# A change to a kernel

A Trainium2 kernel in raw Bass. Each change is traced through the code before it is run; then its result is given, and at the end why.

## The inputs

From the reference program:

~~~python
D_MODEL = 1024
BATCH = 1
SEQ = 512
DEPTH = 1
DEC_BATCH = 8
DEC_SEQ = 4
PAST_LEN = 4096
PAGE_SIZE = 128
EPS = 1e-6
CONV_W = 4
RG_WIDTH = D_MODEL
RG_BLOCKS = 8
RG_BLOCK_W = RG_WIDTH // RG_BLOCKS
RG_C = 8.0
SSD_INNER = 2 * D_MODEL
SSD_HEADDIM = 64
SSD_HEADS = SSD_INNER // SSD_HEADDIM
SSD_GROUPS = 4
SSD_STATE = 128
SSD_GN = SSD_GROUPS * SSD_STATE
SSD_CONV_DIM = SSD_INNER + 2 * SSD_GN
SSD_CHUNK = 128
PEER_HEADS = 8
PEER_NKEYS = 128
PEER_EXPERTS = PEER_NKEYS * PEER_NKEYS
PEER_KEY_DIM = 256
PEER_HALF = PEER_KEY_DIM // 2
PEER_TOPK = 16
PEER_BLOCK = 128
IN_SIZES = (RG_WIDTH, RG_WIDTH, SSD_INNER, SSD_CONV_DIM, SSD_HEADS, 2 * D_MODEL)
IN_WIDTH = sum(IN_SIZES)
IN_SPLITS = [int(v) for v in np.cumsum(IN_SIZES)[:-1]]
kernel_name = 'hawk_ssd_peer_hybrid_step'
~~~

The reference program's inputs, by name, type and shape:

~~~text
x_prompt: float32 [1, 512, 1024]
x_sample: float32 [8, 4, 1024]
state_rg_h: float32 [1, 8, 1024]
state_rg_conv: float32 [1, 8, 3, 1024]
state_ssd_h: float32 [1, 8, 32, 64, 128]
state_ssd_conv: float32 [1, 8, 3, 3072]
norm_mix: float32 [1, 1024]
w_in: float32 [1, 1024, 9248]
rg_conv_w: float32 [1, 4, 1024]
rg_conv_b: float32 [1, 1024]
rg_wa: float32 [1, 8, 128, 128]
rg_ba: float32 [1, 1024]
rg_wx: float32 [1, 8, 128, 128]
rg_bx: float32 [1, 1024]
rg_lam: float32 [1, 1024]
w_rg_out: float32 [1, 1024, 1024]
ssd_conv_w: float32 [1, 4, 3072]
ssd_conv_b: float32 [1, 3072]
ssd_dt_bias: float32 [1, 32]
ssd_a_log: float32 [1, 32]
ssd_d: float32 [1, 32]
ssd_norm: float32 [1, 2048]
w_ssd_out: float32 [1, 2048, 1024]
w_out: float32 [1, 1024, 1024]
norm_ffn: float32 [1, 1024]
peer_wq: float32 [1, 1024, 2048]
peer_keys: float32 [1, 8, 2, 128, 128]
peer_u: float32 [1, 16384, 1024]
peer_v: float32 [1, 16384, 1024]
norm_final: float32 [1024]
~~~

## The kernel

This version passes the check below. Parts that the changes do not touch are left out, as marked.

~~~python
from contextlib import ExitStack
import numpy as np
import concourse.bass as bass
from concourse import mybir
F32 = mybir.dt.float32
F32R = mybir.dt.float32r
U32 = mybir.dt.uint32
ALU = mybir.AluOpType
ACT = mybir.ActivationFunctionType
AX_X = mybir.AxisListType.X
P = 128
D_MODEL = 1024
SEQ = 512
DEC_B, DEC_L = 8, 4
DEC = DEC_B * DEC_L
TOK = SEQ + DEC
# ... lines 17 to 20 left out
KT = D_MODEL // P
INNER = 2 * D_MODEL
NH, HD, NG, NST = 32, 64, 4, 128
HPG = NH // NG
XB = INNER // P
CONVB = XB + 2 * NG
RGB = D_MODEL // P
CH = 128
NCH = SEQ // CH
TILES = NCH + 1
PH, NKEYS, TOPK = 8, 128, 16
HS = 2 * PH
ROW = 2 * D_MODEL
NEG = -1e30
LOWEST = -3e38
GELU_C = 0.044715
GELU_S = float(np.sqrt(2.0 / np.pi))
RINGW = 4
U_XBC, U_GB, U_Z, U_SO, U_RG, U_GA, U_WO, U_WQ, UNITS = 0, 24, 32, 48, 64, 80, 96, 104, 120
O_XBC, O_Z, O_SO, O_RG, O_GA, O_WO, O_WQ = 0, 24, 40, 48, 64, 80, 88
SAMP0 = PAD + TOK
# ... lines 42 to 51 stand in the diff
PCOL, NPAR = {}, 0
for _n, _w in _PARAMS:
    PCOL[_n] = (NPAR, _w)
# ... lines 55 to 61 left out
class Chain:
    def __init__(self, eng, sem):
        self.eng, self.sem, self.base, self.k, self.it, self.per = eng, sem, 0, 0, None, 0
# ... lines 65 to 68 left out
    def step(self, ins):
        ins.then_inc(self.sem, 1)
        self.k += 1
    def wait(self):
        self.eng.wait_ge(self.sem, self.value())
    def link(self, ins):
        self.step(ins)
        self.wait()
    def enter(self, it, per):
        self.base += self.k
        self.k, self.it, self.per = 0, it, per
    def leave(self, n):
        assert self.k == self.per, f"steps in a pass: {self.k}, not {self.per}"
        self.base += n * self.per
        self.k, self.it = 0, None
def hybrid_layer(nc, a):
    with ExitStack() as ctx:
        def sb(name, shape, dt=F32):
            return ctx.enter_context(nc.sbuf_tensor("s_" + name, shape, dt))
        def sem(name):
            return ctx.enter_context(nc.semaphore(name))
        ps = ctx.enter_context(nc.psum_tensor("ps", [P, 8, 512], F32))
        WORK = 16448
# ... lines 92 to 97 left out
        R1 = region("r1", 2 * KT * TOK)
        R2 = region("r2", CONVB * TOK)
        R3 = region("r3", (RINGW + 2) * KT * P)
        R4 = region("r4", WORK)
        h0 = sb("h0", [P, 2, INNER])
        def view(region, at, *shape):
            v = region[:, at:at + int(np.prod(shape))]
            if len(shape) == 2:
                return v.rearrange("p (a b) -> p a b", b=shape[1])
            if len(shape) == 3:
                return v.rearrange("p (a b c) -> p a b c", b=shape[1], c=shape[2])
            return v
        def places(region, start, end, **shapes):
            out, at = {}, start
            for name, shape in shapes.items():
                out[name] = view(region, at, *shape)
                at += int(np.prod(shape))
            assert at <= end, (at, end)
            return out
        X = view(R1, 0, KT, TOK)
        HN = view(R1, KT * TOK, KT, TOK)
        wring = view(R3, 0, RINGW, KT, P)
        whi = view(R3, RINGW * KT * P, 2, KT, P)
        XBC = view(R2, 0, CONVB, TOK)
        M = XBC[:, XB:XB + KT, :]
        R = XBC[:, 0:KT, :]
# ... lines 124 to 131 stand in the diff
        sq, cb, acc, rs, gate, yf, ssq, tt = w.values()
        w = places(R4, LOW2, WORK, sp1=(168,), sp2=(168,), sp3=(168,), sp4=(168,), dt_row=(TOK,))
        sp1, sp2, sp3, sp4, dt_row = w.values()
        x2b = view(R4, WORK - 2 * TOK, 2, TOK)
# ... lines 136 to 139 left out
        w = places(R4, 0, KT * TOK, tr=(TOK,), ti=(TOK,), a=(TOK,), q=(TOK,), h=(TOK,), g3=(TOK,))
        rg_tr, rg_ti, rg_a, rg_q, rg_h, rg_g3 = w.values()
        rg_g, rg_g2 = gate, yf
        w = places(R4, 0, WORK, xdt=(INNER,), xs2=(INNER,), xd=(2, XB * CH), hT=(INNER,), bt=(NG * NST,),
# ... lines 144 to 158 stand in the diff
        wax = sb("wax", [P, 2, 2, P])
        hist = sb("hist", [P, CONVB + RGB, DEC_B, PAD])
        rgh0 = sb("rgh0", [P, RGB, DEC_B])
        hist_p = sb("hist_p", [P, CONVB + RGB, PAD])
# ... lines 163 to 168 left out
        epst = sb("epst", [P, 1])
        fss = sb("fss", [P, 2 * TILES])
        tk_v, tk_i, tk_if = sb("tk_v", [P, 2, TOPK]), sb("tk_i", [P, 2, TOPK], U32), sb("tk_if", [P, 2, TOPK])
        tk_fv, tk_fi = sb("tk_fv", [P, TOPK]), sb("tk_fi", [P, TOPK], U32)
# ... lines 173 to 181 stand in the diff
        def pcol(name, i, k=None):
            if k is None:
                return pc(name).unsqueeze(2)[:, i, :]
            return pc(name).rearrange("p (b k) -> p b k", k=CONV_W)[:, i, k:k + 1]
        def cc(name, n=P):
            o, m = CCOL[name]
            return con[0:n, o:o + m]
        ident, tri, ones = cc("ident"), cc("tri"), cc("ones")
        def first_pass(i):
# ... lines 191 to 199 stand in the diff
            return ps[:, 2 * p:2 * p + 2, 0:HALF]
        def bc(v, n):
            return v.unsqueeze(2).to_broadcast([v.shape[0], v.shape[1], n])
# ... lines 203 to 211 left out
        w_hi, w_lo, unit_done = (sem(n) for n in ("w_hi", "w_lo", "unit_done"))
# ... lines 213 to 216 left out
        xn_ready, hn_hi, hn_ready, set_ready = (sem(n) for n in ("xn_ready", "hn_hi", "hn_ready", "set_ready"))
# ... lines 218 to 230 left out
        h0_in, h0_out = [sem("h0_in0"), sem("h0_in1")], [sem("h0_out0"), sem("h0_out1")]
        yg_ready, yg_sq, ssq_ready, yf_ready = (sem(n) for n in ("yg_ready", "yg_squared", "ssq_ready", "yf_ready"))
        y_hi, y_gated, m_ready = (sem(n) for n in ("y_hi", "y_gated", "m_ready"))
        wax_ready, ax_mm, rg_ri, rg_at, rg_arg = (sem(n) for n in ("wax_ready", "ax_mm", "rg_ri", "rg_at", "rg_arg"))
        rg_root, rg_scanned, g_in, g_u, g_th = (sem(n) for n in ("rg_root", "rg_scanned", "g_in", "g_u", "g_th"))
# ... lines 236 to 247 stand in the diff
        def _(sp):
            sp.dma_start(con[:], a["consts"]).then_inc(ld_c, 16)
            for i in range(4):
                sp.dma_start(X[:, 2 * i:2 * i + 2, :], a["x"][:, 2 * i:2 * i + 2, :]).then_inc(ld_xp[i], 16)
            sp.dma_start(par[:], a["params"]).then_inc(ld_c, 16)
            sp.dma_start(wdt, a["wdt"]).then_inc(ld_s, 16)
            for j in range(RINGW):
                sp.dma_start(wring[:, j], a["wstream"][j]).then_inc(w_full[j], 16)
            sp.dma_start(hist[:], a["hist"]).then_inc(ld_s, 16)
            sp.dma_start(rgh0[:], a["rgh0"]).then_inc(ld_s, 16)
            def refill(i):
                for j in range(RINGW):
                    sp.wait_ge(unit_done, (i - 1) * RINGW + (j + 1))
                    sp.dma_start(wring[:, j], a["wstream"][i * RINGW + j]).then_inc(w_full[j], 16)
            with sp.Fori(1, U_WO // RINGW + 1) as i:
                refill(i)
            sp.wait_ge(unit_done, U_WO)
            sp.dma_start(X, a["x"]).then_inc(ld_x, 16)
            with sp.Fori(U_WO // RINGW + 1, UNITS // RINGW) as i:
                refill(i)
            sp.wait_ge(state_kept, CONVB + RGB)
            sp.wait_ge(r_ready, RGB)
            sp.dma_start(a["hist_s"], hist[:].rearrange("p n b l -> p n (b l)")).then_inc(stored, 16)
# ... lines 271 to 288 stand in the diff
            def unit(u, slot, p, rhs, start=True, stop=True, blocks=None):
                pe.wait_ge(w_lo, u + 1)
                w_high, w_low, (x_high, x_low) = whi[:, slot % 2], wring[:, slot], rhs
                for k in range(KT):
                    if blocks is not None:
                        pe.wait_ge(blocks[0], blocks[1] + k + 1)
                    for t, (wp, xp) in enumerate(((w_high, x_high), (w_high, x_low), (w_low, x_high))):
                        for h in range(2):
                            last = pe.matmul(ps[:, 2 * p + h, 0:HALF], fr(wp[:, k, :]),
                                             fr(xp[:, k, h * HALF:(h + 1) * HALF]),
                                             start=start and k == 0 and t == 0, stop=stop and k == KT - 1 and t == 2)
                last.then_inc(unit_done, 1)
# ... lines 301 to 327 left out
            hn_parts = (HN, X)
            for k in range(KT):
                pe.wait_ge(hn_ready, k + 1)
# ... lines 331 to 549 left out
            def turn(b):
# ... lines 551 to 556 left out
                pe.transpose(ps[0:DEC, 5, 0:P], x2b[:, p, SEQ:TOK], ident).then_inc(x2t_mm, 1)
# ... lines 558 to 566 left out
                    row_squares(b - 2)
            turn(KT - 1)
# ... lines 569 to 621 stand in the diff
            def root(src, dst, scale, done):
                act.activation(dst, src, ACT.Sqrt, bias=epst[:, 0:1], scale=scale).then_inc(done, 1)
            def high(u, slot, fills):
                act.wait_ge(w_full[slot], fills * 16)
                act.activation(fr(whi[:, slot % 2]), wring[:, slot], ACT.Copy).then_inc(w_hi, 1)
            def done(i, u0, c):
                act.wait_ge(unit_done, i * RINGW + (u0 + c + 1))
            def done_and_next(i, u0, c):
                done(i, u0, c)
                after_next(i, u0, c)
# ... lines 632 to 635 left out
            def normalised_high(count):
                for k in range(KT):
                    act.wait_ge(xn_ready, count * KT + k + 1)
                    act.activation(fr(HN[:, k, :]), X[:, k, :], ACT.Copy).then_inc(hn_hi, 1)
            for i in range(4):
                act.wait_ge(ld_xp[i], 16)
                act.activation(sq[:, 2 * i:2 * i + 2, :], X[:, 2 * i:2 * i + 2, :], ACT.Square).then_inc(sq_ready, 1)
            for j in range(2):
                act.dma_start(h0[:, j, :], a["sample_h_in"][j]).then_inc(h0_in[j], 16)
# ... lines 645 to 651 left out
            act.activation(halves(dt_row[0:NH, :]), ps[0:NH, 6:8, 0:HALF], ACT.Copy).then_inc(dtt_ready, 1)
            def to_conv(n, p, banks, frees, first=False):
# ... lines 654 to 657 left out
                act.activation(seqs(cb[:, p, :])[:, :, PAD:SEQW],
                               ps[:, 2 * banks + 1, SEQ - HALF:HALF].rearrange("p (b l) -> p b l", l=DEC_L),
                               ACT.Copy).then_inc(out_free[frees], 1)
            def silu_out(n, p):
                act.wait_ge(conv_done, n + 1)
                act.activation(XBC[:, n, :], acc[:, p, 0:TOK], ACT.Silu).then_inc(xbc_ready, 1)
# ... lines 664 to 776 left out
            def rg_block(i, j, first=False):
# ... lines 778 to 797 left out
                act.activation(rg_q, rg_tr, ACT.Tanh, scale=cab, bias=cab).then_inc(rg_at, 1)
                act.wait_ge(g_u, b + 1)
                act.activation(rg_g2[:, j, :], rg_g3, ACT.Tanh, scale=GELU_S).then_inc(g_th, 1)
                act.wait_ge(rg_arg, b + 1)
                act.activation(rg_q, tt[:, 0, :], ACT.Sqrt, scale=-0.25).then_inc(rg_root, 1)
            act.wait_ge(y_gated, XB)
# ... lines 804 to 809 left out
            with act.Fori(0, KT // 2) as i:
                for j in range(2):
                    done_and_next(i, U_GA, 2 * j)
                    act.wait_ge(m_ready, i * 2 + (j + KT))
                    act.activation(halves(gate[:, 0, :]), outb(0), ACT.Tanh, scale=0.5).then_inc(out_free[0], 1)
# ... lines 815 to 817 left out
            for b in range(KT):
# ... lines 819 to 821 left out
                act.activation(X[:, b, :], x2b[:, p, :], ACT.Copy).then_inc(out_free[p], 1)
                act.activation(sq2[b], x2b[:, p, :], ACT.Square).then_inc(sq_ready, 1)
                act.wait_ge(x2t_mm, b + 1)
                act.activation(X2T[:, 0:NCH, b * P:(b + 1) * P], ps[:, 4, :].rearrange("p (t d) -> p t d", d=P),
                               ACT.Copy).then_inc(x2t_ready, 1)
                act.activation(X2T[0:DEC, NCH, b * P:(b + 1) * P], ps[0:DEC, 5, 0:P], ACT.Copy).then_inc(x2t_ready, 1)
            act.dma_start(rows, a["rows"]).then_inc(ld_rows, 16)
            act.wait_ge(out_free[1], O_WQ // 2)
# ... lines 830 to 905 stand in the diff
            ch.step(pool.memset(fss[:], 0.0))
            ch.step(pool.memset(cb[:, :, 0:PAD], 0.0))
# ... lines 908 to 1008 left out
            pool.wait_ge(unit_done, U_WO)
            pool.memset(X2T[:, NCH, :], 0.0).then_inc(set_ready, 1)
            lows(U_WO, U_WQ)
# ... lines 1012 to 1036 stand in the diff
            def normalise(count):
                gain = "norm_mix" if count == 1 else "norm_ffn"
                dve.wait_ge(root_ready, 1 if count == 1 else 3)
                ch.link(dve.reciprocal(rs, rs))
                for k in range(KT + 1):
# ... lines 1042 to 1044 left out
                    if k:
                        dve.wait_ge(hn_hi, (count - 1) * KT + k)
                        dve.tensor_tensor(fr(X[:, k - 1, :]), X[:, k - 1, :], fr(HN[:, k - 1, :]),
                                          ALU.subtract).then_inc(hn_ready, 1)
# ... lines 1049 to 1069 left out
            ch.wait()
# ... lines 1071 to 1298 left out
            with dve.Fori(0, KT) as b:
                ch.enter(b, 2)
                dve.wait_ge(out_free[0], b + (O_GA // 2 + 1))
                dve.wait_ge(unit_done, b * 2 + (U_GA + 2))
                dve.scalar_tensor_tensor(out=halves(tt[:, 0, :]), in0=halves(gate[:, 0, :]), scalar=1.0, in1=outb(1),
                                         op0=ALU.add, op1=ALU.mult).then_inc(out_free[1], 1)
# ... lines 1305 to 1312 left out
            for b in range(KT):
                p = b % 2
                dve.wait_ge(unit_done, U_WO + b + 1)
# ... lines 1316 to 1319 left out
                dve.scalar_tensor_tensor(out=halves(x2b[:, p, :]), in0=outb(p), scalar=0.5, in1=halves(X[:, b, :]),
                                         op0=ALU.mult, op1=ALU.add).then_inc(x2_ready, 1)
            normalise(2)
            dve.wait_ge(ss_root, 1)
            dve.wait_ge(ld_rows, 16)
# ... lines 1325 to 1337 stand in the diff
                apart()
                ch.link(dve.max(vals[:, 0:8], src))
                apart()
                ch.step(dve.max_index(idxs[:, 0:8], vals[:, 0:8], src))
                ch.link(dve.match_replace(src2, vals[:, 0:8], src, LOWEST))
                apart()
# ... lines 1344 to 1358 stand in the diff
                ch.link(dve.tensor_tensor(tk_eq, bc(tk_abf[:].rearrange("p s k -> p (s k)"), TOPK),
                                          bc1(cc("iota"), 2 * TOPK), ALU.is_equal))
                for s in range(2):
                    ev = tk_eq[:, s * TOPK:(s + 1) * TOPK, :]
# ... lines 1363 to 1436 stand in the diff
def _chan(v):
    v = np.asarray(v)
# ... lines 1439 to 1458 left out
def kernel(**inputs):
# ... lines 1460 to 1465 left out
    rgx, rgg, z, xbc, dt, ga, gb = (w_in[:, cuts[i]:cuts[i + 1]] for i in range(7))
    b1 = {k: _blocks(v, KT)[:, 0] for k, v in dict(
        rgx=rgx, rgg=rgg, z=z, xbc=xbc, ga=ga, gb=gb, rgo=g["w_rg_out"][0], wo=g["w_out"][0], wq=g["peer_wq"][0]).items()}
# ... lines 1469 to 1476 stand in the diff
        "wax": np.stack([g["rg_wa"][0], g["rg_wx"][0]], 1).transpose(2, 0, 1, 3),
        "keys": g["peer_keys"][0].reshape(HS, NKEYS, P).transpose(2, 0, 1),
        "hist": np.concatenate([_chan(g["state_ssd_conv"][0]), _chan(g["state_rg_conv"][0])], 1),
# ... lines 1480 to 1486 stand in the diff
        "ssd_d": _chan(np.repeat(g["ssd_d"][0], HD)),
        "conv_w": _chan(g["ssd_conv_w"][0]), "conv_b": _chan(g["ssd_conv_b"][0]),
# ... lines 1489 to 1517 left out
~~~

## The check

Each version is built for the chip and then run in the instruction-level simulator with its race detector on. The run must end, and the outputs must be finite and agree with the reference within bounds. A version can fail by a data race, a semaphore race, a deadlock, NaN or inf, wrong values, a read of memory that it has not written, or a refusal by the build. The simulator fills memory that was never written with NaN and refuses most reads of bytes that still belong to an earlier tile. The race detector takes semaphore waits and drains, with what follows from them, as order. Queue order serves between TensorE's matmuls and transposes, except in the row-tile case below; on another engine it does not order a compute instruction's write after an earlier compute instruction's read, whatever the distance. It also counts as data races, when nothing orders them, two engines on one PSUM bank and 32-partition quadrant, reads included; two matmuls from different row tiles of one tiling mode into one bank and quadrant; and two Pool instructions in which different Q7 cores both read or both write the same 16 partitions, the cores being counted from each operand's start partition. A wait on an engine's compute instruction covers its earlier compute instructions. Most reads of SBUF or PSUM bytes last written under another tensor's name are refused, padding included.

## Change 1, to the kernel above

~~~diff
--- before.py
+++ after.py
@@ -42,10 +42,11 @@
 SEQW = PAD + DEC_L
 CBW = SAMP0 + DEC_B * SEQW
 CONVN = CBW - PAD
-ITERS = NCH * 4 + 1
+GT = 32
+GROUPS = NCH * 4 + 1
 SLOTS = 2 * TOPK
 RING = 8
-GROUP = 2
+ZW = GT * GT + GT
 _PARAMS = [("norm_mix", KT), ("norm_ffn", KT), ("ssd_norm", XB), ("ssd_d", XB), ("conv_w", CONVB * CONV_W),
            ("conv_b", CONVB), ("rg_conv_w", RGB * CONV_W), ("rg_conv_b", RGB), ("rg_ba", RGB), ("rg_bx", RGB),
            ("rg_lam", RGB), ("dt_bias", NH), ("a_log", NH)]
@@ -124,8 +125,9 @@
         wax_all = view(R2, KT * TOK, RGB, 2, P)
         keys = view(R2, 2 * KT * TOK - HS * NKEYS, HS, NKEYS)
         X2T = view(R2, 0, TILES, D_MODEL)
-        scs = R2[:, XB * TOK:XB * TOK + HS * NKEYS]
-        rows = view(R2, XB * TOK + HS * NKEYS, 2, D_MODEL)
+        ZB = view(R2, XB * TOK, 2, ZW)
+        rows = view(R2, XB * TOK + 2 * ZW, 2, D_MODEL)
+        evac, squares = view(R2, 2 * KT * TOK - HS * NKEYS, 2, 512), R2[:, 2 * KT * TOK - D_MODEL:2 * KT * TOK]
         LOW2 = WORK - KT * TOK
         w = places(R4, 0, LOW2, sq=(KT, TOK), cb=(2, CBW), acc=(2, CBW), rs=(TOK,), gate=(2, TOK),
                    yf=(2, TOK), ssq=(TOK,), t=(2, TOK))
@@ -144,15 +146,16 @@
                    cbs=(NG, CH), seg=(2, 512), dec=(2, 512), wgt=(2, 512), eas=(512,), yt=(512,))
         xdt, xs2, xd, hT, bt, cbs, seg, dec, wgt, eas, yt = w.values()
         bm = seg
-        w = places(R4, 0, WORK - 2 * TOK, SC=(ITERS, 512), H2T=(TILES, D_MODEL), tb=(D_MODEL,))
-        SC, H2T, tb = w.values()
-        h2s, qs = tb, x2b
-        w = places(R2, TILES * D_MODEL, 2 * KT * TOK - HS * NKEYS, s=(2, NKEYS), s2=(2, NKEYS), c=(TOPK * TOPK,),
+        w = places(R4, 0, WORK - 4 * TOK, SC=(GROUPS, 4 * NKEYS), H2T=(TILES, D_MODEL))
+        SC, H2T = w.values()
+        qs = view(R4, WORK - 4 * TOK, 4, TOK)
+        w = places(R2, TILES * D_MODEL, 2 * KT * TOK - HS * NKEYS, s2=(2, NKEYS), c=(TOPK * TOPK,),
                    c2=(TOPK * TOPK,), eq=(2 * TOPK, TOPK))
-        tk_s, tk_s2, tk_c, tk_c2, tk_eq = w.values()
-        ring = [h0[:, i, :] for i in range(2)] + [R1[:, i * ROW:(i + 1) * ROW] for i in range(3)] \
-            + [R3[:, i * ROW:(i + 1) * ROW] for i in range(3)]
-        diag = view(R1, 3 * ROW, 4, P)
+        tk_s2, tk_c, tk_c2, tk_eq = w.values()
+        tbg = h0[:, 0, :].rearrange("p (a b) -> p a b", b=D_MODEL)
+        spare = [h0[:, 1, i * D_MODEL:(i + 1) * D_MODEL] for i in range(2)] \
+            + [R1[:, i * D_MODEL:(i + 1) * D_MODEL] for i in range(8)] + [R3[:, i * D_MODEL:(i + 1) * D_MODEL] for i in range(6)]
+        uring, vring = spare[0:RING], spare[RING:2 * RING]
         par, con = sb("par", [P, NPAR]), sb("con", [P, NCON])
         wdt_all = region("wdt", 2 * KT * NH)
         wdt, wdt_hi = view(wdt_all, 0, KT, NH), view(wdt_all, KT * NH, KT, NH)
@@ -173,9 +176,11 @@
         tk_ab, tk_abf = sb("tk_ab", [P, 2, TOPK], U32), sb("tk_abf", [P, 2, TOPK])
         tk_sel = sb("tk_sel", [P, 2, TOPK])
         tk_nm, tk_e, tk_sum, tk_r = sb("tk_nm", [P, 1]), sb("tk_e", [P, TOPK]), sb("tk_sum", [P, 1]), sb("tk_r", [P, 1])
-        gidx, gw = sb("gidx", [P, 2, TOPK], U32), sb("gw", [P, 2, TOPK])
-        act_z, slot_w = sb("act_z", [P, 2, TOPK]), sb("slot_w", [P, 2, TOPK])
-        g1, g3, gth = sb("g1", [P, GROUP]), sb("g3", [P, GROUP]), sb("gth", [P, GROUP])
+        gidx, gw = sb("gidx", [P, 2, SLOTS], U32), sb("gw", [P, 2, SLOTS])
+        gidxT = sb("gidxT", [P, 3, GT], U32)
+        act_z = sb("act_z", [P, SLOTS])
+        g1, g3, gth = sb("g1", [P, SLOTS]), sb("g3", [P, SLOTS]), sb("gth", [P, SLOTS])
+        slot_w, slot_wT = g1, g3
         def pc(name):
             o, n = PCOL[name]
             return par[:, o:o + n]
@@ -191,9 +196,6 @@
             return isinstance(i, int) and i == 0
         def tokens(k, c):
             return XBC[:, k, c * CH:(c + 1) * CH if c < NCH else TOK]
-        def halfway(half):
-            n = TOPK // GROUP // 2
-            return range(half * n, (half + 1) * n)
         def halves(v):
             return v.rearrange("p (h t) -> p h t", h=2)
         def outb(p):
@@ -236,12 +238,12 @@
         r_ready = sem("r_ready")
         x2_ready, x2t_mm, x2t_ready, ss_ready = (sem(n) for n in ("x2_ready", "x2t_mm", "x2t_ready", "ss_ready"))
         ss_root = sem("ss_root")
-        q_ready, sc_mm, sc_ready, sc_moved = (sem(n) for n in ("q_ready", "sc_mm", "sc_ready", "sc_moved"))
-        h2t_ready, h2s_moved = (sem(n) for n in ("h2t_ready", "h2s_moved"))
-        fv_ready, ex_ready, idx_ready, gl_in = (sem(n) for n in ("fv_ready", "ex_ready", "idx_ready", "gl_in"))
-        gl_th, w_ready, diag_ready, slot_free = (sem(n) for n in ("gl_th", "w_ready", "diag_ready", "slot_free"))
-        flushed = sem("flushed")
-        gath = [sem(f"gathered{i}") for i in range(RING)]
+        q_ready, sc_mm, sc_ready, h2t_ready = (sem(n) for n in ("q_ready", "sc_mm", "sc_ready", "h2t_ready"))
+        tb_full = [sem("tb_full0"), sem("tb_full1")]
+        fv_ready, ex_ready, idx_ready, idxT_ready = (sem(n) for n in ("fv_ready", "ex_ready", "idx_ready", "idxT_ready"))
+        gl_in, gl_th, w_ready, zb_set = (sem(n) for n in ("gl_in", "gl_th", "w_ready", "zb_set"))
+        u_free, v_free, evac_done, flushed = (sem(n) for n in ("u_free", "v_free", "evac_done", "flushed"))
+        u_in, v_in = [sem(f"u_in{i}") for i in range(RING)], [sem(f"v_in{i}") for i in range(RING)]
         fin_mm, fin_ready, stored = (sem(n) for n in ("fin_mm", "fin_ready", "stored"))
         block = ctx.enter_context(nc.Block())
         @block.sync
@@ -271,18 +273,24 @@
             sp.dma_start(a["hist_p"], hist_p[:]).then_inc(stored, 16)
             sp.dma_start(a["rgho"], rgho[:]).then_inc(stored, 16)
             sp.wait_ge(h2t_ready, 1)
-            for q in range(4):
-                sp.dma_start(H2T[32 * q:32 * q + DEC, TILES - 1, :], h2s[0:DEC, :]).then_inc(h2s_moved, 16)
-            sp.wait_ge(sc_ready, HS)
-            for q in range(4):
-                sp.dma_start(SC[32 * q:32 * q + DEC, ITERS - 1, :],
-                             scs[0:DEC, 512 * q:512 * (q + 1)]).then_inc(sc_moved, 16)
-            for i in range(TILES):
+            for j in range(2):
+                sp.wait_ge(h0_out[j], 16 * DEC_B // 2)
+            def store(i):
                 sp.wait_ge(fin_ready, i + 1)
                 if i < NCH:
                     sp.dma_start(a["y_prompt"][i * CH:(i + 1) * CH, :], X2T[:, i, :]).then_inc(stored, 16)
                 else:
                     sp.dma_start(a["y_sample"], X2T[0:DEC, i, :]).then_inc(stored, 16)
+            for g in range(GROUPS):
+                if g >= 2:
+                    sp.wait_ge(u_free, (g - 1) * SLOTS)
+                t0 = GT * (g % 4)
+                for q in range(4):
+                    sp.dma_start(tbg[GT * q:GT * (q + 1), g % 2, :], H2T[t0:t0 + GT, g // 4, :]).then_inc(tb_full[g % 2], 16)
+                if g >= 7 and g % 4 == 3:
+                    store((g - 7) // 4)
+            store(NCH - 1)
+            store(NCH)
             sp.wait_ge(stored, 16 * (3 + TILES))
         @block.tensor
         def _(pe):
@@ -569,53 +577,58 @@
             row_squares(KT - 2)
             row_squares(KT - 1)
             pe.wait_ge(ld_late, 32)
-            def scores(q, p, first=False):
-                pe.wait_ge(q_ready, q + 1)
-                if not first:
-                    pe.wait_ge(sc_ready, q - 1)
-                for i in range(NCH):
-                    pe.matmul(ps[:, 4 + p, i * CH:(i + 1) * CH], qs[:, p, i * CH:(i + 1) * CH], keys[:, q, :],
-                              start=True, stop=True)
-                pe.matmul(ps[0:DEC, 6 + p, 0:NKEYS], qs[:, p, SEQ:TOK], keys[:, q, :],
-                          start=True, stop=True).then_inc(sc_mm, 1)
-            def query(i, j, first=False):
-                if not first:
-                    pe.wait_ge(q_ready, i * RINGW + (j - 1))
-                unit(i * RINGW + (U_WQ + j), j, j % 2, hn_parts, blocks=(hn_ready, KT) if first and j == 0 else None)
+            def scores(i):
+                pe.wait_ge(q_ready, 4 * (i + 1))
+                if i:
+                    pe.wait_ge(sc_ready, i)
+                for g in range(GROUPS):
+                    for q in range(4):
+                        hs = (2 * q + i // 2) * 2 + i % 2
+                        out = ps[GT * q:GT * (q + 1), 4 + g // 4, (g % 4) * NKEYS:(g % 4 + 1) * NKEYS] if g < GROUPS - 1 \
+                            else ps[GT * q:GT * (q + 1), i, 512 - NKEYS:512]
+                        last = pe.matmul(out, qs[:, q, GT * g:GT * (g + 1)], keys[:, hs, :], start=True, stop=True)
+                last.then_inc(sc_mm, 1)
             pe.wait_ge(out_free[0], O_WQ // 2)
             pe.wait_ge(out_free[1], O_WQ // 2)
-            query(0, 0, True)
-            query(0, 1, True)
-            scores(0, 0, True)
-            query(0, 2)
-            scores(1, 1, True)
-            query(0, 3)
-            scores(2, 0)
-            with pe.Fori(1, HS // RINGW) as i:
+            for i in range(HS // RINGW):
                 for j in range(RINGW):
-                    query(i, j)
-                    scores(i * RINGW + (j - 1), (j - 1) % 2)
-            scores(HS - 1, 1)
-            def experts(it):
-                if isinstance(it, int):
-                    pe.wait_ge(q_ready, HS)
-                else:
-                    pe.wait_ge(flushed, it)
-                for s in range(SLOTS):
-                    pe.wait_ge(diag_ready, it * SLOTS + (s + 1))
+                    n = i * RINGW + j
+                    if n >= 2:
+                        pe.wait_ge(q_ready, n - 1)
+                    unit(U_WQ + n, j, j % 2, hn_parts, blocks=(hn_ready, KT) if n == 0 else None)
+                    if i and j == 0:
+                        scores(i - 1)
+            scores(HS // RINGW - 1)
+            def total(g):
+                pe.wait_ge(evac_done, g + 1)
+                if g >= 4 and g % 4 == 0:
+                    pe.wait_ge(flushed, g // 4)
+                o = GT * (g % 4)
+                for h in range(2):
+                    last = pe.matmul(ps[o:o + GT, 2 + h, :], cc("sel"), evac[:, h, :], start=True, stop=True)
+                last.then_inc(fin_mm, 1)
+            def values(g):
+                bank = 4 * (g % 2)
+                pe.wait_ge(w_ready, g + 1)
+                if g >= 2:
+                    pe.wait_ge(evac_done, g - 1)
+                for quad in range(GT // 4):
+                    if g and quad == 3:
+                        total(g - 1)
+                    for c in range(4):
+                        n = g * GT + quad * 4 + c
+                        pe.wait_ge(v_in[n % RING], (n // RING + 1) * 16)
                     for h in range(2):
-                        last = pe.matmul(ps[:, h, :], diag[:, s % 4, :],
-                                         ring[s % RING][:, D_MODEL + 512 * h:D_MODEL + 512 * (h + 1)],
-                                         start=s == 0, stop=s == SLOTS - 1)
-                    last.then_inc(slot_free, 1)
-            experts(0)
-            with pe.Fori(1, ITERS) as it:
-                experts(it)
-            pe.wait_ge(flushed, ITERS)
-            for h in range(2):
-                last = pe.matmul(ps[0:DEC, 2 + h, :], cc("sel"), X2T[:, TILES - 1, 512 * h:512 * (h + 1)],
-                                 start=True, stop=True)
-            last.then_inc(fin_mm, 1)
+                        for c in range(4):
+                            t = quad * 4 + c
+                            last = pe.matmul(ps[GT * c:GT * (c + 1), bank + h, :], ZB[:, g % 2, 31 * t + 31:31 * t + 63],
+                                             vring[(g * GT + t) % RING][:, 512 * h:512 * (h + 1)],
+                                             start=quad == 0, stop=quad == GT // 4 - 1)
+                    last.then_inc(v_free, 1)
+            pe.wait_ge(sc_ready, 5)
+            for g in range(GROUPS):
+                values(g)
+            total(GROUPS - 1)
         @block.scalar
         def _(act):
             ch = Chain(act, act_s)
@@ -830,76 +843,64 @@
             act.wait_ge(stat_ready, 3)
             root(ps[:, 6:8, 0:HALF], halves(rs), 1.0 / D_MODEL, root_ready)
             normalised_high(1)
-            def token_norms(i0, i1, base, squares):
-                for i in range(i0, i1):
-                    m = CH if i < NCH else DEC
-                    act.activation(squares[0:m, :], X2T[0:m, i, :], ACT.Square,
-                                   accum_out=fss[0:m, i:i + 1]).then_inc(ss_ready, 1)
-                    act.wait_ge(ss_ready, base + i + 1)
-                root(fss[:, i0:i1], fss[:, TILES + i0:TILES + i1], 1.0 / D_MODEL, ss_root)
+            def token_square(i, count, squares):
+                m = CH if i < NCH else DEC
+                act.activation(squares[0:m, :], X2T[0:m, i, :], ACT.Square,
+                               accum_out=fss[0:m, i:i + 1]).then_inc(ss_ready, 1)
+                act.wait_ge(ss_ready, count)
             act.wait_ge(x2t_ready, 2 * KT)
-            token_norms(0, TILES, 0, tb)
-            scsv = scs.rearrange("p (q n) -> p q n", n=NKEYS)
-            def keep_query(i, c):
-                done_and_next(i, U_WQ, c)
-                if not (isinstance(i, int) and i * RINGW + c < 2):
-                    act.wait_ge(sc_mm, i * RINGW + (c - 1))
-                act.activation(halves(qs[:, c % 2, :]), outb(c % 2), ACT.Copy).then_inc(q_ready, 1)
-            def keep_scores(q, p):
-                act.wait_ge(sc_mm, q + 1)
-                for i in range(NCH):
-                    ch.step(act.activation(SC[:, i * 4:(i + 1) * 4, :].rearrange("p r (k n) -> p (r k) n", n=NKEYS)[:, q, :],
-                                           ps[:, 4 + p, i * NKEYS:(i + 1) * NKEYS], ACT.Copy))
-                act.activation(scsv[0:DEC, q, :], ps[0:DEC, 6 + p, 0:NKEYS], ACT.Copy).then_inc(sc_ready, 1)
+            for i in range(TILES):
+                token_square(i, i + 1, H2T[:, NCH, :])
+            root(fss[:, 0:TILES], fss[:, TILES:2 * TILES], 1.0 / D_MODEL, ss_root)
+            normalised_high(1)
+            def keep_query(n):
+                done_and_next(n // RINGW, U_WQ, n % RINGW)
+                if n >= RINGW:
+                    act.wait_ge(sc_mm, n // RINGW)
+                act.activation(halves(qs[:, n % RINGW, :]), outb(n % 2), ACT.Copy).then_inc(q_ready, 1)
+            def keep_scores(i):
+                act.wait_ge(sc_mm, i + 1)
+                act.activation(SC[:, 0:GROUPS - 1, i * NKEYS:(i + 1) * NKEYS],
+                               ps[:, 4:8, :].rearrange("p b (g n) -> p (b g) n", n=NKEYS), ACT.Copy).then_inc(sc_ready, 1)
             def softmax_exp(h):
                 act.wait_ge(fv_ready, h + 1)
                 act.activation(tk_e[:], tk_fv[:], ACT.Exp, bias=tk_nm[:, 0:1], accum_out=tk_sum[:]).then_inc(ex_ready, 1)
-            last_group = HS // RINGW - 1
-            keep_query(0, 0)
-            for c in range(1, RINGW):
-                keep_query(0, c)
-                keep_scores(c - 1, (c - 1) % 2)
-            with act.Fori(1, last_group) as i:
-                for c in range(RINGW):
-                    keep_query(i, c)
-                    keep_scores(i * RINGW + (c - 1), (c - 1) % 2)
-            softmax_exp(0)
-            for c in range(RINGW):
-                keep_query(last_group, c)
-                keep_scores(last_group * RINGW + c - 1, (c - 1) % 2)
-            keep_scores(HS - 1, 1)
-            def groups(it, j, half):
-                for q in halfway(half):
-                    gi = it * (SLOTS // GROUP) + (j * (TOPK // GROUP) + q + 1)
-                    act.wait_ge(gl_in, gi)
-                    act.activation(gth[:], g3[:], ACT.Tanh, scale=GELU_S).then_inc(gl_th, 1)
-                    act.wait_ge(w_ready, gi)
-                    for s in range(GROUP):
-                        sl = j * TOPK + q * GROUP + s
-                        if not (first_pass(it) and sl < 4):
-                            act.wait_ge(slot_free, it * SLOTS + (sl - 3))
-                        act.activation(diag[:, sl % 4, :], ident, ACT.Copy,
-                                       scale=slot_w[:, j, q * GROUP + s:q * GROUP + s + 1]).then_inc(diag_ready, 1)
-            def experts(it, last=False):
-                groups(it, 0, 0)
-                if not first_pass(it):
-                    softmax_exp(it * 2 + 1)
-                groups(it, 0, 1)
-                groups(it, 1, 0)
-                if last:
-                    act.wait_ge(flushed, ITERS - 1)
-                    token_norms(0, NCH, TILES, squares)
-                else:
-                    softmax_exp(it * 2 + 2)
-                groups(it, 1, 1)
-            squares = SC[:, 0:2, :].rearrange("p a b -> p (a b)")
+            for n in range(HS):
+                keep_query(n)
+                if n >= RINGW and n % RINGW == 1:
+                    keep_scores(n // RINGW - 1)
+                if n == 2 * RINGW + 3:
+                    softmax_exp(0)
+            keep_scores(HS // RINGW - 1)
+            act.activation(SC[:, GROUPS - 1, :].rearrange("p (i n) -> p i n", n=NKEYS), ps[:, 0:4, 512 - NKEYS:512],
+                           ACT.Copy).then_inc(sc_ready, 1)
+            def empty(g):
+                act.wait_ge(v_free, (g + 1) * (GT // 4))
+                if g:
+                    act.wait_ge(fin_mm, g)
+                act.activation(evac, ps[:, 4 * (g % 2):4 * (g % 2) + 2, :], ACT.Copy).then_inc(evac_done, 1)
+            def token_norm(i):
+                act.wait_ge(flushed, i + 1)
+                token_square(i, TILES + i + 1, squares)
+                root(fss[:, i:i + 1], fss[:, TILES + i:TILES + i + 1], 1.0 / D_MODEL, ss_root)
+            def gelu_tanh(g):
+                act.wait_ge(gl_in, g + 1)
+                act.activation(gth[:], g3[:], ACT.Tanh, scale=GELU_S).then_inc(gl_th, 1)
             softmax_exp(1)
-            experts(0)
-            with act.Fori(1, ITERS - 1) as it:
-                experts(it)
-            experts(ITERS - 1, True)
-            act.wait_ge(flushed, ITERS + 1)
-            token_norms(NCH, TILES, TILES, squares)
+            for g in range(GROUPS):
+                if g + 1 < GROUPS:
+                    softmax_exp(2 * g + 2)
+                if g >= 2:
+                    empty(g - 2)
+                if g + 1 < GROUPS:
+                    softmax_exp(2 * g + 3)
+                if g >= 5 and g % 4 == 1:
+                    token_norm((g - 5) // 4)
+                gelu_tanh(g)
+            empty(GROUPS - 2)
+            token_norm(NCH - 1)
+            empty(GROUPS - 1)
+            token_norm(NCH)
         @block.gpsimd
         def _(pool):
             ch = Chain(pool, pool_s)
@@ -1012,25 +1013,39 @@
             lows(U_WQ, UNITS - RINGW)
             low(UNITS - 2, RINGW - 2)
             low(UNITS - 1, RINGW - 1)
-            def gathers(it, j):
-                pool.wait_ge(idx_ready, it * 2 + (j + 1))
-                for s in range(TOPK):
-                    sl = j * TOPK + s
-                    if first_pass(it) and sl == 2:
-                        pool.wait_ge(unit_done, UNITS)
-                    if not (first_pass(it) and sl < RING):
-                        pool.wait_ge(slot_free, it * SLOTS + (sl - RING + 1))
-                        pool.nop(nofuse=True)
-                    pool.indirect_dma_start(ring[sl % RING], None, a["uv"],
-                                            bass.IndirectOffsetOnAxis(ap=gidx[:, j, s:s + 1], axis=0)
-                                            ).then_inc(gath[sl % RING], 16)
+            pool.wait_ge(unit_done, U_WQ)
+            pool.memset(ZB, 0.0).then_inc(zb_set, 1)
+            def gather_u(g, s):
+                n = g * SLOTS + s
+                if s % TOPK == 0:
+                    pool.wait_ge(idx_ready, 2 * g + s // TOPK + 1)
+                if n == 2:
+                    pool.wait_ge(unit_done, UNITS)
+                if n >= RING:
+                    pool.wait_ge(u_free, n - RING + 1)
+                pool.nop(nofuse=True)
+                pool.indirect_dma_start(uring[n % RING], None, a["u"],
+                                        bass.IndirectOffsetOnAxis(ap=gidx[:, g % 2, s:s + 1], axis=0)
+                                        ).then_inc(u_in[n % RING], 16)
+            def gather_v(g, t):
+                n = g * GT + t
+                if t == 0:
+                    pool.wait_ge(idxT_ready, g + 1)
+                if n >= RING:
+                    pool.wait_ge(v_free, (n - RING) // 4 + 1)
+                pool.nop(nofuse=True)
+                pool.indirect_dma_start(vring[n % RING], None, a["v"],
+                                        bass.IndirectOffsetOnAxis(ap=gidxT[:, g % 3, t:t + 1], axis=0)
+                                        ).then_inc(v_in[n % RING], 16)
             for j in range(2):
                 pool.wait_ge(h0_out[j], 16 * DEC_B // 2)
-            gathers(0, 0)
-            gathers(0, 1)
-            with pool.Fori(1, ITERS) as it:
-                gathers(it, 0)
-                gathers(it, 1)
+            for s in range(SLOTS):
+                gather_u(0, s)
+            for g in range(GROUPS):
+                for t in range(GT):
+                    gather_v(g, t)
+                    if g + 1 < GROUPS:
+                        gather_u(g + 1, t)
         @block.vector
         def _(dve):
             ch = Chain(dve, dve_s)
@@ -1325,13 +1340,12 @@
             ch.link(dve.reciprocal(fss[:, TILES:2 * TILES], fss[:, TILES:2 * TILES]))
             for i in range(TILES):
                 m = CH if i < NCH else DEC
-                last = dve.scalar_tensor_tensor(out=H2T[:, i, :] if i < NCH else h2s[0:m, :], in0=X2T[0:m, i, :],
+                last = dve.scalar_tensor_tensor(out=H2T[0:m, i, :], in0=X2T[0:m, i, :],
                                                 scalar=fss[0:m, TILES + i:TILES + i + 1], in1=rows[0:m, 0, :],
                                                 op0=ALU.mult, op1=ALU.mult)
                 if i < NCH:
                     ch.step(last)
             last.then_inc(h2t_ready, 1)
-            SCh = SC.rearrange("p t (j s n) -> p t j s n", j=2, n=NKEYS)
             def apart():
                 dve.nop(nofuse=True)
             def top16(vals, idxs, src, src2):
@@ -1344,15 +1358,16 @@
                 ch.link(dve.max(vals[:, 8:16], src2))
                 apart()
                 ch.link(dve.max_index(idxs[:, 8:16], vals[:, 8:16], src2))
-            def route(it, j, h):
-                ch.link(dve.tensor_copy(tk_s, SCh[:, it, j]))
-                for s in range(2):
-                    top16(tk_v[:, s, :], tk_i[:, s, :], tk_s[:, s, :], tk_s2[:, s, :])
+            def route_keys(g, j, s):
+                i = 2 * j + s
+                top16(tk_v[:, s, :], tk_i[:, s, :], SC[:, g, i * NKEYS:(i + 1) * NKEYS], tk_s2[:, s, :])
+            def route_pairs():
                 ch.step(dve.tensor_copy(tk_if[:], tk_i[:]))
                 ch.link(dve.tensor_tensor(tk_c.rearrange("p (a b) -> p a b", b=TOPK), bc(tk_v[:, 0, :], TOPK),
                                           bc1(tk_v[:, 1, :], TOPK), ALU.add))
                 top16(tk_fv[:], tk_fi[:], tk_c, tk_c2[:])
                 dve.tensor_scalar(tk_nm[:], tk_fv[:, 0:1], -1.0, None, ALU.mult).then_inc(fv_ready, 1)
+            def route_rows(g, j):
                 ch.step(dve.tensor_scalar(tk_ab[:, 0, :], tk_fi[:], 4, None, ALU.logical_shift_right))
                 ch.link(dve.tensor_scalar(tk_ab[:, 1, :], tk_fi[:], 15, None, ALU.bitwise_and))
                 ch.link(dve.tensor_copy(tk_abf[:], tk_ab[:]))
@@ -1363,74 +1378,85 @@
                     ch.step(dve.tensor_tensor(ev, ev, bc1(tk_if[:, s, :], TOPK), ALU.mult))
                 ch.wait()
                 ch.link(dve.tensor_reduce(tk_sel[:].rearrange("p s k -> p (s k)"), tk_eq, AX_X, ALU.add))
-                dve.scalar_tensor_tensor(out=gidx[:, j, :], in0=tk_sel[:, 0, :], scalar=float(NKEYS), in1=tk_sel[:, 1, :],
-                                         op0=ALU.mult, op1=ALU.add).then_inc(idx_ready, 1)
-                dve.wait_ge(ex_ready, h + 1)
+                dve.scalar_tensor_tensor(out=gidx[:, g % 2, j * TOPK:(j + 1) * TOPK], in0=tk_sel[:, 0, :], scalar=float(NKEYS),
+                                         in1=tk_sel[:, 1, :], op0=ALU.mult, op1=ALU.add).then_inc(idx_ready, 1)
+                dve.wait_ge(ex_ready, 2 * g + j + 1)
                 ch.link(dve.reciprocal(tk_r[:], tk_sum[:]))
-                ch.link(dve.tensor_scalar(gw[:, j, :], tk_e[:], tk_r[:, 0:1], 0.5, ALU.mult, ALU.mult))
-            ROUTE = 27
-            def slots(it, j, half):
-                for q in halfway(half):
-                    gi = it * (SLOTS // GROUP) + (j * (TOPK // GROUP) + q + 1)
-                    for s in range(GROUP):
-                        k = q * GROUP + s
-                        sl = j * TOPK + k
-                        dve.wait_ge(gath[sl % RING], it * 64 + (sl // RING + 1) * 16)
-                        u = ring[sl % RING][:, 0:D_MODEL]
-                        ch.step(dve.tensor_tensor_reduce(out=u, in0=u, in1=tb, scale=1.0, scalar=0.0, op0=ALU.mult,
-                                                         op1=ALU.add, accum_out=act_z[:, j, k:k + 1]))
-                    ch.wait()
-                    z = act_z[:, j, q * GROUP:(q + 1) * GROUP]
-                    ch.link(dve.tensor_tensor(g1[:], z, z, ALU.mult))
-                    ch.link(dve.tensor_scalar(g1[:], g1[:], GELU_C, 1.0, ALU.mult, ALU.add))
-                    dve.tensor_tensor(g3[:], g1[:], z, ALU.mult).then_inc(gl_in, 1)
-                    dve.wait_ge(gl_th, gi)
-                    ch.link(dve.scalar_tensor_tensor(out=g1[:], in0=gth[:], scalar=1.0, in1=z, op0=ALU.add, op1=ALU.mult))
-                    dve.tensor_tensor(slot_w[:, j, q * GROUP:(q + 1) * GROUP], g1[:], gw[:, j, q * GROUP:(q + 1) * GROUP],
-                                      ALU.mult).then_inc(w_ready, 1)
-            SLOTC = (TOPK // GROUP) * (GROUP + 3)
-            def flush(it, tile):
-                dve.wait_ge(slot_free, it * SLOTS)
-                y = X2T[:, tile, :].rearrange("p (h d) -> p h d", h=2)
-                dve.tensor_tensor(y, ps[:, 0:2, :], y, ALU.add).then_inc(flushed, 1)
+                ch.step(dve.tensor_scalar(gw[:, g % 2, j * TOPK:(j + 1) * TOPK], tk_e[:], tk_r[:, 0:1], 0.5,
+                                          ALU.mult, ALU.mult))
+            def rows_by_token(g):
+                dve.wait_ge(idx_ready, 2 * g + 2)
+                if g >= 3:
+                    dve.wait_ge(v_free, (g - 2) * (GT // 4))
+                dve.transpose(gidxT[:, g % 3, :], gidx[:, g % 2, :]).then_inc(idxT_ready, 1)
+            def dot(g, s):
+                n = g * SLOTS + s
+                dve.wait_ge(u_in[n % RING], (n // RING + 1) * 16)
+                u = uring[n % RING]
+                dve.tensor_tensor_reduce(out=u, in0=u, in1=tbg[:, g % 2, :], scale=1.0, scalar=0.0, op0=ALU.mult,
+                                         op1=ALU.add, accum_out=act_z[:, s:s + 1]).then_inc(u_free, 1)
+            def slot_weights(g):
+                dve.wait_ge(u_free, (g + 1) * SLOTS)
+                ch.wait()
+                ch.link(dve.tensor_tensor(g1[:], act_z[:], act_z[:], ALU.mult))
+                ch.link(dve.tensor_scalar(g1[:], g1[:], GELU_C, 1.0, ALU.mult, ALU.add))
+                dve.tensor_tensor(g3[:], g1[:], act_z[:], ALU.mult).then_inc(gl_in, 1)
+                dve.wait_ge(gl_th, g + 1)
+                ch.link(dve.scalar_tensor_tensor(out=g1[:], in0=gth[:], scalar=1.0, in1=act_z[:], op0=ALU.add, op1=ALU.mult))
+                ch.link(dve.tensor_tensor(slot_w[:], g1[:], gw[:, g % 2, :], ALU.mult))
+                ch.link(dve.transpose(slot_wT[:], slot_w[:]))
+                if g >= 2:
+                    dve.wait_ge(v_free, (g - 1) * (GT // 4))
+                dve.tensor_copy(ZB[:, g % 2, 0:GT * GT].rearrange("p (t n) -> p t n", n=GT)[:, :, GT - 1],
+                                slot_wT[:]).then_inc(w_ready, 1)
+            def flush(i):
+                m = CH if i < NCH else DEC
+                dve.wait_ge(fin_mm, min(4 * i + 4, GROUPS))
+                y = X2T[0:m, i, :].rearrange("p (h d) -> p h d", h=2)
+                dve.tensor_tensor(y, ps[0:m, 2:4, :], y, ALU.add).then_inc(flushed, 1)
+            def final_norm(i):
+                m = CH if i < NCH else DEC
+                dve.wait_ge(ss_root, 2 + i)
+                ch.link(dve.reciprocal(fss[:, TILES + i:TILES + i + 1], fss[:, TILES + i:TILES + i + 1]))
+                dve.scalar_tensor_tensor(out=X2T[0:m, i, :], in0=X2T[0:m, i, :], scalar=fss[0:m, TILES + i:TILES + i + 1],
+                                         in1=rows[0:m, 1, :], op0=ALU.mult, op1=ALU.mult).then_inc(fin_ready, 1)
+            def route(g, j):
+                route_keys(g, j, 0)
+                route_keys(g, j, 1)
+                route_pairs()
+                route_rows(g, j)
             dve.wait_ge(sc_ready, 2)
-            route(0, 0, 0)
+            route(0, 0)
             dve.wait_ge(sc_ready, 4)
-            route(0, 1, 1)
-            dve.wait_ge(h2s_moved, 64)
-            def iteration(it, tile, prev_tile, last=False):
-                ch.link(dve.tensor_copy(tb, H2T[:, tile, :]))
-                if prev_tile is not None:
-                    flush(it, prev_tile)
-                slots(it, 0, 0)
-                if prev_tile is not None:
-                    route(it, 1, it * 2 + 1)
-                slots(it, 0, 1)
-                slots(it, 1, 0)
-                if last:
-                    final_norm(0, NCH, 2)
-                else:
-                    route(it + 1, 0, it * 2 + 2)
-                slots(it, 1, 1)
-            def final_norm(i0, i1, roots):
-                m = CH if i0 < NCH else DEC
-                dve.wait_ge(ss_root, roots)
-                ch.link(dve.reciprocal(fss[:, TILES + i0:TILES + i1], fss[:, TILES + i0:TILES + i1]))
-                for i in range(i0, i1):
-                    dve.scalar_tensor_tensor(out=X2T[0:m, i, :], in0=X2T[0:m, i, :], scalar=fss[0:m, TILES + i:TILES + i + 1],
-                                             in1=rows[0:m, 1, :], op0=ALU.mult, op1=ALU.mult).then_inc(fin_ready, 1)
-            dve.wait_ge(sc_ready, HS)
-            iteration(0, 0, None)
-            dve.wait_ge(sc_moved, 64)
-            with dve.Fori(1, ITERS - 1) as it:
-                ch.enter(it - 1, 1 + 2 * (ROUTE + SLOTC))
-                iteration(it, it // 4, (it - 1) // 4)
-                ch.leave(ITERS - 2)
-            iteration(ITERS - 1, NCH, NCH - 1, True)
-            flush(ITERS, NCH)
-            dve.wait_ge(fin_mm, 1)
-            dve.tensor_copy(X2T[0:DEC, NCH, :].rearrange("p (h d) -> p h d", h=2), ps[0:DEC, 2:4, :]).then_inc(flushed, 1)
-            final_norm(NCH, TILES, 3)
+            route(0, 1)
+            rows_by_token(0)
+            dve.wait_ge(zb_set, 1)
+            dve.wait_ge(sc_ready, 5)
+            for g in range(GROUPS):
+                dve.wait_ge(tb_full[g % 2], 64 * (g // 2 + 1))
+                for s in range(SLOTS):
+                    if g + 1 < GROUPS:
+                        for j in range(2):
+                            if s == 11 * j + 2:
+                                route_keys(g + 1, j, 0)
+                            if s == 11 * j + 5:
+                                route_keys(g + 1, j, 1)
+                            if s == 11 * j + 8:
+                                route_pairs()
+                            if s == 11 * j + 11:
+                                route_rows(g + 1, j)
+                        if s == 23:
+                            rows_by_token(g + 1)
+                    if g >= 5 and g % 4 == 1 and s == 25:
+                        flush((g - 5) // 4)
+                    if g >= 5 and g % 4 == 1 and s == 30:
+                        final_norm((g - 5) // 4)
+                    dot(g, s)
+                slot_weights(g)
+            flush(NCH - 1)
+            final_norm(NCH - 1)
+            flush(NCH)
+            final_norm(NCH)
 def _blocks(w, kb):
     i, o = w.shape
     return w.reshape(i // P // kb, kb, P, o // P, P).transpose(3, 0, 2, 1, 4)
@@ -1469,8 +1495,9 @@
     so = _blocks(g["w_ssd_out"][0], KT).reshape(2 * KT, P, KT, P)
     rg = np.stack([b1["rgx"], b1["rgg"]], 1).reshape(2 * KT, P, KT, P)
     gr = np.stack([b1["ga"], b1["rgo"]], 1).reshape(2 * KT, P, KT, P)
+    order = [(2 * q + i // 2) * 2 + i % 2 for i in range(HS // RINGW) for q in range(RINGW)]
     arrays = {
-        "wstream": np.concatenate([b1["xbc"], b1["gb"], b1["z"], so, rg, gr, b1["wo"], b1["wq"]], 0),
+        "wstream": np.concatenate([b1["xbc"], b1["gb"], b1["z"], so, rg, gr, b1["wo"], b1["wq"][order]], 0),
         "x": _chan(x),
         "consts": _constants(),
         "wdt": dt.reshape(KT, P, NH).transpose(1, 0, 2),
@@ -1480,7 +1507,7 @@
         "rgh0": _chan(g["state_rg_h"][0]),
         "sample_h_in": g["state_ssd_h"][0].reshape(DEC_B, INNER, NST).transpose(0, 2, 1),
         "rows": np.broadcast_to(np.stack([g["norm_ffn"][0], g["norm_final"]]), (P, 2, D_MODEL)),
-        "uv": np.concatenate([g["peer_u"][0], g["peer_v"][0]], 1),
+        "u": g["peer_u"][0], "v": g["peer_v"][0],
     }
     par = {
         "norm_mix": _chan(g["norm_mix"][0]), "norm_ffn": _chan(g["norm_ffn"][0]), "ssd_norm": _chan(g["ssd_norm"][0]),
~~~

### Trace

1. The hunks in order.
- Constants: `ITERS`, `GROUP` become `GROUPS` = 17, `GT` = 32, `ZW` = 1056.
- R2 views: `scs` goes, `ZB`, `evac`, `squares` come, `rows` moves.
- R4: `SC`, `H2T`, a four-slot `qs`. Rings: `tbg`, `uring`, `vring`.
- Small tiles: `gidx`, `gw`, `gidxT`, `act_z`, `g1`, `g3`, `gth`, aliases `slot_w`, `slot_wT`.
- `halfway` removed. Semaphores replaced (`tb_full`, `u_free`, `v_free`, `evac_done`, `zb_set`, `u_in`, `v_in`, `idxT_ready`).
- SP: `tbg` loads and interleaved stores.
- PE: `scores`, `values`, `total`. ACT: `token_square`, a `normalised_high(1)` line, `keep_query`, `keep_scores`, `empty`.
- Pool: `ZB` memset, `gather_u`, `gather_v`. DVE: routing, `dot`, `slot_weights`, `flush`.
- Host: `order`, separate `u` and `v`.

2. Space inside the regions. R4: 17*512 + 5*1024 = 13824, under WORK - 4*544 = 14272. R2: `ZB` 8704..10816, `rows` to 12864, under 13056. `tk_*` ends at 5120+256+256+256+512 = 6400, under 6656; `evac` 6656..7680, `squares` 7680..8704. R1 holds 8*1024 = 8192 of 8704; R3 holds 6*1024 = 6144 exactly. Nothing overruns.

3. Do `evac` and `squares` overwrite live keys? `keys` spans 6656..8704. `empty(0)` waits `v_free` 8, which follows `pe.wait_ge(sc_ready, 5)`, after the last scores. The keys are dead by then.

4. Score banks. Group g goes to bank 4+g//4; group 16 goes to bank i, columns 384:512, beside `outb` columns 0:272. Can ACT read bank 0 while `scores(0)` writes it? `scores(0)` follows unit 4 and waits `q_ready` 4, so keep_query(3) is finished. `keep_query(4)` carries `act.wait_ge(sc_mm, 1)`, so its read of banks 0 and 1 is behind the scores. Trip i=2: `scores(1)` writes bank 1 with `q_ready` 8, and keep_query(8) waits `sc_mm` 2. The final `scores(3)` has `q_ready` 16. Later `start=True` matmuls in banks 0 to 3 clear bits, not data, so columns 384:512 keep their scores. No collision here.

5. Liveness of that phase. `softmax_exp(0)` at n=11 needs `route(0, 0)`, which waits `sc_ready` 2, given by keep_scores(1) at n=9. `scores(2)` after unit 12 needs `q_ready` 12 and `sc_ready` 2. It advances.

6. Normalisation on ACT, the hunk at 830. The unchanged context is
`root(ps[:, 6:8, 0:HALF], halves(rs), 1.0 / D_MODEL, root_ready)` and `normalised_high(1)`. The added lines after the token squares are
`root(fss[:, 0:TILES], ...)` and again `normalised_high(1)`. The first call is not marked removed, so the body runs twice. What does it do?
`act.wait_ge(xn_ready, count * KT + k + 1)` then `act.activation(fr(HN[:, k, :]), X[:, k, :], ACT.Copy).then_inc(hn_hi, 1)`.
On the second call the waits are `xn_ready` 9..16, all already met by the first call. They hold nothing back.

7. What DVE does meanwhile: `normalise(2)` waits `hn_hi` 8+k and writes `X[:, k - 1, :]` as X minus HN, the low part, with `hn_ready`. For k=1 it waits `hn_hi` 9, up to k=8 with 16. The first ACT call alone supplies 9..16. After it, X[k] holds the low half and HN[k] the high half, and PE takes `hn_parts = (HN, X)` in the units from `U_WQ`, behind `hn_ready`.

8. Is the second ACT pass ordered after those accesses? Between the two calls ACT waits only on `x2t_ready` 16 and `ss_ready` 1..5, both incremented by ACT itself. Take blocks 6 and 7. The `xn_ready` 16 increment belongs to loop trip k=7, before that trip's subtraction of block 6 and before trip 8's subtraction of block 7. So ACT's second read of X[6], X[7] and second write of HN[6], HN[7] have no order against DVE's write of X and read of HN. Blocks 0..5 are behind the DVE subtraction through that increment, yet not behind PE: unit 104 reads HN[0] after `hn_ready` 9, and the first `unit_done` wait for a query, in `keep_query(0)`, comes after the second pass. ACT writes HN while PE may read it. The Trainium skill's picture says the engines run independently and order only through semaphores; none stands here.

9. The values also suffer: for blocks 0..5 X is certainly already the low part, so the second copy puts the low part in HN. Queries computed from that would lose the high half of the operand, so scores and top-16 choices change. Whether unit 104 meets old or new bytes depends on timing; units near 119 would certainly read the damaged HN, since `keep_query(0)` must run before unit 106 passes `q_ready` 1. So on a chip wrong values stand behind the race.

10. The remaining places. `gather_u` at n=2 waits `unit_done` UNITS before R1 is overwritten; slots 0 and 1 lie in h0[1], behind the `h0_out` waits, as do the SP loads of `tbg`. The `ZB` memset waits `unit_done` U_WQ, so M is finished, and DVE waits `zb_set`. `values(g)` alternates banks 0,1 and 4,5 behind `evac_done` g-1; each c writes its own quadrant, a column tile, so `start` bits stay apart. `total` uses banks 2,3 and waits `flushed` g//4 at g=4,8,12,16. The tail goes fin_mm 16, flush(3), token_norm(3), empty(16), total(16), flush(4), with no cycle. In `gidxT`, three slots, the rewrite for g waits `v_free` (g-2)*8, so group g-3 is consumed. Diagonals: column 31 of row t in `ZB` with window 31t+31..31t+63 puts the weight at 32t+31, output row t of its quadrant. These close.

11. Weighing. The block layout, ring counts and banks hold. The repeated `normalised_high(1)` does not: unordered ACT accesses to HN and X against DVE (blocks 6, 7) and PE (HN, all blocks) exist on every schedule, and the detector should meet them at the first query unit, before any output is compared. Wrong values are the consequence ranked second. The forecast is a data race on HN/X.

Verdict before the run: it fails with a data race (chance of passing: 4 in 100).

### Result

The version failed with a data race.

~~~text
RaceCondition: Single-core race (core 0)
WRITE(s_r1_rounded_49) without proper synchronization with prior op READ(s_r1_rounded_49) which is PE instruction #6055, but this WRITE is only synchronized with PE instructions through #6002.
Prior Instruction I-4152 :  PE Matmult out=[dt.float32@ps_set+1024:[[4096, 128], [1, 272]]] in=[dt.float32r@s_r1_rounded_49_set+4352:[[8704, 128], [1, 272]], dt.float32r@s_r3_rounded_51_set+1024:[[6144, 128], [1, 128]]] start_tensor_calc=False stop_tensor_calc=False tile_size=(128, 128) tile_position=(0, 0) 
Current Instruction I-7925 : ACT Activation wait:S[xn_ready]>=9 out=[dt.float32r@s_r1_rounded_49_set+4352:[[8704, 128], [1, 544]]] in=[dt.float32@s_r1_set:[[8704, 128], [1, 544]], 0, 1, 0] func=ActivationFunctionType.Copy  update:S[hn_hi]++1
~~~

## Trying a fix

Steps 6 and 8 found it: the added second `normalised_high(1)` is ACT I-7925, waiting `xn_ready`>=9 and rewriting HN[0] at offset 4352. PE #6055 (I-4152) reads HN[0] with `wring[:, 1]` at 1024, thus unit 105; ACT is synchronised only through #6002. Each block needs one pass.

~~~diff
--- before.py
+++ after.py
@@ -853,5 +853,4 @@
                 token_square(i, i + 1, H2T[:, NCH, :])
             root(fss[:, 0:TILES], fss[:, TILES:2 * TILES], 1.0 / D_MODEL, ss_root)
-            normalised_high(1)
             def keep_query(n):
                 done_and_next(n // RINGW, U_WQ, n % RINGW)
~~~

The first call still supplies `hn_hi` 9 to 16, which is all that `normalise(2)` waits for, and HN then stays untouched while the query units read it. No later wait counts on the eight extra increments. The risk is a second fault hidden behind this early stop: the new expert pipeline with its rings, `evac`, `ZB` and bank handovers has not yet run. Its recounted waits close, so passing is likely. Chance of passing: 84 in 100.

The patched version passed the check.

The pass confirms that the second call alone caused the reported race and that the rest passes in the simulator; the patched version was not run on a chip. The patch cures the fault: one pass of HN feeds the query units. It gives up nothing of the block layout, and the printed lines show no other place to mend. The forecast's "all that `normalise(2)` waits for" is false: it also waits for `root_ready` 3.

## Why change 1 failed

The rule is in the check's description: a write after another engine's read needs order from semaphore waits or drains. When an engine waits again for a count that it has already waited for, and the semaphore has not been lowered or reset in between, the second wait adds no order. Before the change the scalar block made a single call of `normalised_high(1)`. DVE's subtraction waited for `hn_hi`, PE waited for `hn_ready`, and so the write of each HN block came before its readers.

A chip would be harmed (not run): for blocks 0 to 5 at least, X already holds the low part, so the second copy replaces the high half and the later query units compute from damaged operands.

The trace in hindsight. The forecast of a data race was right, and steps 6 to 8 decided it. Step 11 is false in "should meet them at the first query unit": the reported read has slot 1 and bank 2, which is unit 105, the second query unit. Step 8's order of `xn_ready` against the subtractions leans on left-out lines of `normalise`. The pass of the patched version bears out the conclusions of steps 2 to 5 and step 10 for the simulator. Step 9's wrong values come from the same call, and the patched version does not have them.

To carry over. When a change rewrites a block around a call that copies one shared buffer into another, count how often the call now stands, and check whether semaphore waits met by its first run still order the second against readers released by the first.
